# A change to a kernel

A Trainium2 kernel in Tile for eight cores. Each change is traced through the code before it is run; then its result is given, and at the end why.

## The reference

~~~python
import math
import jax, jax.numpy as jnp
from jax import lax
import numpy as np
D_MODEL = 1024
BATCH = 1
SEQ = 512
DEPTH = 2
HEAD_DIM = 64
A_GROUPS = ((128, 1), (512, 4), (2048, 16))
A_HEADS_PER_GROUP = 4
A_HEADS = A_HEADS_PER_GROUP * len(A_GROUPS)
A_WIDTH = A_HEADS * HEAD_DIM
B_HEADS = D_MODEL // HEAD_DIM
B_WIDTH = B_HEADS * HEAD_DIM
N_A = DEPTH // 2
N_B = DEPTH - N_A
D_FF = 2816
CONV_W = 3
ROPE_DIM = HEAD_DIM // 4
ROPE_THETA = 500000.0
BLK = 128
EPS = 1e-6
NEG = -1e30
kernel_name = "yoco_dilated_fox_convffn_trunk"
def rms_norm(x, g):
    x32 = x.astype(jnp.float32)
    y = x32 * lax.rsqrt(jnp.mean(x32 * x32, axis=-1, keepdims=True) + EPS)
    return (y * g.astype(jnp.float32)).astype(x.dtype)
def rope_tables(T):
    pos = jnp.arange(T, dtype=jnp.float32)
    inv = ROPE_THETA ** (-jnp.arange(0, ROPE_DIM, 2, dtype=jnp.float32) / ROPE_DIM)
    ang = pos[:, None] * inv[None, :]
    return jnp.cos(ang), jnp.sin(ang)
def apply_rope(t, cos, sin):
    half = ROPE_DIM // 2
    c = cos[None, :, None, :].astype(t.dtype)
    s = sin[None, :, None, :].astype(t.dtype)
    x1 = t[..., :half]
    x2 = t[..., half:ROPE_DIM]
    return jnp.concatenate([x1 * c - x2 * s, x2 * c + x1 * s, t[..., ROPE_DIM:]], axis=-1)
def banded_attention(q, k, v, n_back):
    N, L, H, D = q.shape
    nb = L // BLK
    qb = q.reshape(N, nb, BLK, H, D)
    kb = k.reshape(N, nb, BLK, H, D)
    vb = v.reshape(N, nb, BLK, H, D)
    def with_prev(t):
        prev = jnp.pad(t[:, :-1], ((0, 0), (1, 0), (0, 0), (0, 0), (0, 0)))
        return jnp.concatenate([prev, t], axis=2)
    kc, vc = with_prev(kb), with_prev(vb)
    s = jnp.einsum('nbqhd,nbkhd->nbhqk', qb, kc).astype(jnp.float32) * (D ** -0.5)
    rel = (jnp.arange(BLK)[:, None] + BLK) - jnp.arange(2 * BLK)[None, :]
    band = (rel >= 0) & (rel <= n_back)
    has_prev = (jnp.arange(nb)[:, None, None] > 0) | (jnp.arange(2 * BLK)[None, None, :] >= BLK)
    mask = band[None] & has_prev
    s = jnp.where(mask[None, :, None], s, NEG)
    m = jnp.max(s, axis=-1, keepdims=True)
    p = jnp.exp(s - m)
    l = jnp.sum(p, axis=-1, keepdims=True)
    o = jnp.einsum('nbhqk,nbkhd->nbqhd', (p / l).astype(v.dtype), vc)
    lse = (m + jnp.log(l))[..., 0]
    return o.reshape(N, L, H, D), lse.transpose(0, 1, 3, 2).reshape(N, L, H)
def dilated_mixer(xn, w_qkv, w_o, cos, sin):
    B, T, _ = xn.shape
    qkv = xn @ w_qkv
    q, k, v = jnp.split(qkv, 3, axis=-1)
    q = apply_rope(q.reshape(B, T, A_HEADS, HEAD_DIM), cos, sin)
    k = apply_rope(k.reshape(B, T, A_HEADS, HEAD_DIM), cos, sin)
    v = v.reshape(B, T, A_HEADS, HEAD_DIM)
    G = A_HEADS_PER_GROUP
    outs, lses = [], []
    for g, (window, r) in enumerate(A_GROUPS):
        L = T // r
        Lp = -(-L // BLK) * BLK
        def gather(t):
            t = t[:, :, g * G:(g + 1) * G].reshape(B, L, r, G, HEAD_DIM)
            t = t.transpose(0, 2, 1, 3, 4).reshape(B * r, L, G, HEAD_DIM)
            return jnp.pad(t, ((0, 0), (0, Lp - L), (0, 0), (0, 0)))
        o, lse = banded_attention(gather(q), gather(k), gather(v), window // r)
        o = o[:, :L].reshape(B, r, L, G, HEAD_DIM).transpose(0, 2, 1, 3, 4).reshape(B, T, G, HEAD_DIM)
        lse = lse[:, :L].reshape(B, r, L, G).transpose(0, 2, 1, 3).reshape(B, T, G)
        outs.append(o)
        lses.append(lse)
    alpha = jax.nn.softmax(jnp.stack(lses, axis=0), axis=0)
    o = jnp.concatenate([outs[g] * alpha[g][..., None].astype(outs[g].dtype)
                         for g in range(len(A_GROUPS))], axis=2)
    return o.reshape(B, T, A_WIDTH) @ w_o
def fox_mixer(xn, w_q, w_o, k, v, c):
    B, T, _ = xn.shape
    q = (xn @ w_q).reshape(B, T, B_HEADS, HEAD_DIM)
    c_t = c.transpose(0, 2, 1)
    scale = HEAD_DIM ** -0.5
    outs = []
    for i in range(T // BLK):
        q0, q1 = i * BLK, (i + 1) * BLK
        s = jnp.einsum('bqhd,bkhd->bhqk', q[:, q0:q1], k[:, :q1]).astype(jnp.float32) * scale
        s = s + (c_t[:, :, q0:q1, None] - c_t[:, :, None, :q1])
        causal = jnp.arange(q0, q1)[:, None] >= jnp.arange(q1)[None, :]
        s = jnp.where(causal, s, NEG)
        p = jax.nn.softmax(s, axis=-1).astype(v.dtype)
        outs.append(jnp.einsum('bhqk,bkhd->bqhd', p, v[:, :q1]))
    o = jnp.concatenate(outs, axis=1)
    return o.reshape(B, T, B_WIDTH) @ w_o
def conv_ffn(xn, w_up, cw, cb, w_down):
    a = xn @ w_up
    T = a.shape[1]
    ap = jnp.pad(a, ((0, 0), (CONV_W - 1, 0), (0, 0)))
    a = sum(ap[:, j:j + T] * cw[j] for j in range(CONV_W)) + cb
    gate, val = jnp.split(a, 2, axis=-1)
    return (jax.nn.gelu(gate, approximate=True) * val) @ w_down
def setup_float32(seed: int = 0) -> dict:
    key = jax.random.key(0)
    ks = jax.random.split(key, 14)
    def nrm(k, shape, fan_in):
        return jax.random.normal(k, shape, jnp.float32) * fan_in ** -0.5
    return {
        "x": jax.random.normal(ks[0], (BATCH, SEQ, D_MODEL), jnp.float32),
        "norm_gains": 1.0 + 0.05 * jax.random.normal(ks[1], (DEPTH, 4, D_MODEL), jnp.float32),
        "w_qkv_a": nrm(ks[2], (N_A, D_MODEL, 3 * A_WIDTH), D_MODEL),
        "w_o_a": nrm(ks[3], (N_A, A_WIDTH, D_MODEL), A_WIDTH),
        "w_q_b": nrm(ks[4], (N_B, D_MODEL, B_WIDTH), D_MODEL),
        "w_o_b": nrm(ks[5], (N_B, B_WIDTH, D_MODEL), B_WIDTH),
        "kv_norm": 1.0 + 0.05 * jax.random.normal(ks[6], (D_MODEL,), jnp.float32),
        "w_kvf": nrm(ks[7], (D_MODEL, 2 * B_WIDTH + B_HEADS), D_MODEL),
        "b_f": 3.0 + 0.5 * jax.random.normal(ks[8], (B_HEADS,), jnp.float32),
        "w_up": nrm(ks[9], (DEPTH, D_MODEL, 2 * D_FF), D_MODEL),
        "conv_w": nrm(ks[10], (DEPTH, CONV_W, 2 * D_FF), CONV_W),
        "conv_b": 0.01 * jax.random.normal(ks[11], (DEPTH, 2 * D_FF), jnp.float32),
        "w_down": nrm(ks[12], (DEPTH, D_FF, D_MODEL), D_FF),
    }
def reference_float32(x, norm_gains, w_qkv_a, w_o_a, w_q_b, w_o_b, kv_norm, w_kvf, b_f,
              w_up, conv_w, conv_b, w_down):
    B, T, _ = x.shape
    cos, sin = rope_tables(T)
    h = x
    k_sh = v_sh = c_sh = None
    for l in range(DEPTH):
        g = norm_gains[l]
        if l < N_A:
            mix = dilated_mixer(rms_norm(h, g[0]), w_qkv_a[l], w_o_a[l], cos, sin)
        else:
            if l == N_A:
                kvf = rms_norm(h, kv_norm) @ w_kvf
                k_sh = kvf[..., :B_WIDTH].reshape(B, T, B_HEADS, HEAD_DIM)
                v_sh = kvf[..., B_WIDTH:2 * B_WIDTH].reshape(B, T, B_HEADS, HEAD_DIM)
                log_f = jax.nn.log_sigmoid((kvf[..., 2 * B_WIDTH:] + b_f).astype(jnp.float32))
                c_sh = jnp.cumsum(log_f, axis=1)
            j = l - N_A
            mix = fox_mixer(rms_norm(h, g[0]), w_q_b[j], w_o_b[j], k_sh, v_sh, c_sh)
        h = h + rms_norm(mix, g[1])
        f = conv_ffn(rms_norm(h, g[2]), w_up[l], conv_w[l], conv_b[l], w_down[l])
        h = h + rms_norm(f, g[3])
    return h
_drawn_inputs = setup_float32
def setup_float32(seed=0):
    import zlib
    import numpy as np
    out = dict(_drawn_inputs(seed))
    spreads = {}
    factors = {'conv_b': 4.734}
    for name, (base, spread) in spreads.items():
        noise = np.random.default_rng([zlib.crc32(name.encode()), seed]).standard_normal(out[name].shape)
        drawn = base * np.exp(spread * noise) if base else spread * noise
        out[name] = __import__('jax').numpy.asarray(drawn.astype(out[name].dtype))
    for name, factor in factors.items():
        out[name] = (out[name] * factor).astype(out[name].dtype)
    return out
def setup_inputs():
    return {k: jnp.asarray(v).astype(jnp.bfloat16) for k, v in setup_float32(0).items()}
def reference(**inputs):
    out = reference_float32(**{k: v.astype(jnp.float32) for k, v in inputs.items()})
    return jax.tree.map(lambda v: v.astype(jnp.bfloat16), out)
~~~

## The kernel

This version passes the check below. Parts that the changes do not touch are left out, as marked.

~~~python
import numpy as np
import ml_dtypes
from concourse import bass, mybir
BF = mybir.dt.bfloat16
F32 = mybir.dt.float32
ACT = mybir.ActivationFunctionType
ALU = mybir.AluOpType
AX = mybir.AxisListType
P = 128
T = 512
D = 1024
KC = 8
TOK = 64
FF = 352
EPS = 1e-6
NEG = -1e30
GROUPS = [list(range(8))]
SUBS = ((0, 128), (128, 128), (256, 96))
def input_shard_spec():
    return {}
def _tables():
    u = np.arange(P)
# ... lines 23 to 26 left out
    for par in range(2):
        res = residues[par]
        for e in range(2):
            tq = 4 * u[:, None] + res[e]
            for b in range(4):
                tk = 4 * u[None, :] + res[b]
                ok = (tq - tk >= 0) & (tq - tk <= 128)
                masks[par, :, e, b * P:(b + 1) * P] = np.where(ok, 0.0, NEG)
            tk = 4 * u[None, :] + res[e]
            causal = tq >= tk
            masks[par, :, e, 512:640] = np.where(causal, 0.0, NEG)
            same = (tq % 16) == (tk % 16)
            masks[par, :, e, 640:768] = np.where(causal & same, 0.0, NEG)
        for b in range(4):
            ang = (4 * u + res[b]).astype(np.float32)[:, None] * inv[None, :]
            c, s = np.cos(ang), np.sin(ang)
            rope[par, :, b, 0] = np.concatenate([c, c], -1)
# ... lines 44 to 51 left out
    consts[:, 256:640] = 1.0
    consts[:, 640:768] = np.where(u[None, :] > u[:, None], NEG, 0.0)
    bf = ml_dtypes.bfloat16
    return masks.reshape(2, P, 1536).astype(bf), rope.reshape(2, P, 128), consts.astype(bf), sel.astype(bf)
def kernel(tc, ins, outs):
# ... lines 57 to 67 left out
    with ExitStack() as st:
        wp = st.enter_context(tc.sbuf_pool(name="wp", bufs=1))
        ps = st.enter_context(tc.psum_pool(name="ps", bufs=1))
        def psum(name, dtype=F32, banks=1):
            n = (512 if dtype == F32 else 1024) * banks
            return ps.tile([P, n], dtype, tag=f"ps{banks}", name=name, bufs=4 if banks == 1 else 2)
        def after(ins, fn):
            with tc.issue_after(ins.ins):
                return fn()
        EXPSET, GELUSET = "natural_log_exp_and_others", "gelu_apprx_tanh_and_others"
        nc.scalar.preload_act_table_set(EXPSET)
        ET = mybir.EngineType
        def warm(dst, n, rhs=None):
            rhs = utri if rhs is None else rhs
            w = rhs.shape[-1]
            for _ in range(n):
                nc.tensor.matmul(dst[:, 0:w], ident, rhs, start=True, stop=True, skip_group_check=True)
        def sb(shape, dtype, name):
            return wp.tile(shape, dtype, name=name)
# ... lines 87 to 89 left out
        nc.scalar.dma_start(out=cst[:], in_=consts_d[:, :])
        ident = cst[:, 0:128]
        utri = cst[:, 128:640]
        cmask = cst[:, 640:768]
# ... lines 94 to 97 left out
        xt_in = [wp.tile([P, D], BF, tag=f"xt{i}", name=f"x{i}") for i in range(4)]
        wqkv = sb([P, KC, 9, 64], BF, "wqkv")
        wq_src = ins["w_qkv_a"][0].rearrange("(c p) (q j f) -> p c q j f", p=P, q=9, j=4)
        def load_x(i):
            pp = par if i < 2 else 1 - par
            nc.sync.dma_start(out=xt_in[i][:], in_=xv[:, i % 2, bass.ds(pp, 1), :].rearrange("u o d -> u (o d)"))
        load_x(0)
        load_x(1)
        rope = sb([P, 4, 2, 16], F32, "rope")
        load_x(2)
        load_x(3)
        for k in range(KC):
            nc.sync.dma_start(out=wqkv[:, k], in_=wq_src[:, k, :, bass.ds(j, 1), :].rearrange("p q o f -> p q (o f)"))
        nc.sync.dma_start(out=rope[:].rearrange("p a b c -> p (a b c)"), in_=rope_d[bass.ds(par, 1)].rearrange("o p f -> p (o f)"))
        mask0 = sb([P, 2, 768], BF, "mask0")
        nc.sync.dma_start(out=mask0[:].rearrange("p a b -> p (a b)"), in_=masks_d[bass.ds(par, 1)].rearrange("o p f -> p (o f)"))
        xown = sb([TOK, D], BF, "xown")
        nc.sync.dma_start(out=xown[:], in_=x[bass.ds(pid * TOK, TOK), :])
        woAB = wp.tile([P, 8, D], BF, tag="big", bufs=2, name="woAB")
        woA, woB = woAB[:, 0:4], woAB[:, 4:8]
        woa = ins["w_o_a"][0].rearrange("(g j f) d -> g f j d", g=3, j=4)
        nc.sync.dma_start(out=woA[0:64], in_=woa[0])
        nc.sync.dma_start(out=woA[64:128], in_=woa[1])
        nc.sync.dma_start(out=woB[0:64], in_=woa[2])
        cw_in = sb([16, FF], BF, "cw_in")
        nc.sync.dma_start(out=cw_in[0:12], in_=ins["conv_w"].rearrange("l j (h f) -> (l j h) f", h=2)[:, bass.ds(pid * FF, FF)])
        nc.sync.dma_start(out=cw_in[12:16], in_=ins["conv_b"].rearrange("l (h f) -> (l h) f", h=2)[:, bass.ds(pid * FF, FF)])
        dep_on = [None]
        def late_dma(**kw):
            d = nc.sync.dma_start(**kw)
            if dep_on[0] is not None:
                tc.add_manual_dep(d.ins, dep_on[0].ins.name, mybir.DependencyInfo(mybir.DependencyClass.Sync, mybir.DependencyReason.DATA), reason="defer")
            return d
        wup, wdn = [], []
        def load_ffn(l):
            w = sb([P, KC, 2, FF], BF, f"wup{l}")
            src = ins["w_up"][l].rearrange("(c p) (g f) -> p c g f", p=P, g=2)
            for k in range(0, KC, 4):
                for g in range(2):
                    late_dma(out=w[:, k:k + 4, g], in_=src[:, k:k + 4, g, bass.ds(pid * FF, FF)])
            d = sb([P, 3, D], BF, f"wdn{l}")
            for s, (o, n) in enumerate(SUBS):
                late_dma(out=d[0:n, s], in_=ins["w_down"][l][bass.ds(pid * FF + o, n), :])
            wup.append(w)
            wdn.append(d)
        load_ffn(0)
        wk = sb([P, KC, P], BF, "wk")
# ... lines 145 to 148 left out
        wob = wp.tile([P, 8, D], BF, tag="big", bufs=2, name="wob")
        def load_layer1():
            late_dma(out=sel[:], in_=sel_d[bass.ds(pid, 1)].rearrange("o p f -> p (o f)"))
            kvf = ins["w_kvf"].rearrange("(c p) f -> p c f", p=P)
            late_dma(out=wv[:], in_=kvf[:, :, bass.ds(pid * P + D, P)])
            late_dma(out=wf[:], in_=kvf[:, :, 2 * D:2 * D + 16])
            late_dma(out=wk[:], in_=kvf[:, :, bass.ds(pid * P, P)])
            late_dma(out=wq[:], in_=ins["w_q_b"][0].rearrange("(c p) f -> p c f", p=P)[:, :, bass.ds(pid * P, P)])
            late_dma(out=bfb[:], in_=ins["b_f"].rearrange("(o f) -> o f", o=1).to_broadcast([P, 16]))
            dep_on[0] = None
        def load_layer1_rest():
            late_dma(out=wob[:], in_=ins["w_o_b"][0].rearrange("(c p) f -> p c f", p=P))
            load_ffn(1)
        onesD = sb([P, P], BF, "onesD")
        nc.vector.memset(onesD[:], 1.0 / D)
        pg = psum("pg", BF)
        nc.tensor.transpose(pg[:, 0:72], gains_in[:], ident[0:72, 0:72])
        gt = sb([P, 72], F32, "gt")
        nc.vector.tensor_copy(gt[:], pg[:, 0:72])
        def gain(l, n, k):
            i = (l * 4 + n) * 8 + k
            return gt[:, i:i + 1]
        def gain_row(l, n):
            i = (l * 4 + n) * 8
            return gt[:, i:i + 8]
        for k in range(KC):
            nc.vector.tensor_scalar(wqkv[:, k], wqkv[:, k], gain(0, 0, k), None, ALU.mult)
        rstd0 = sb([P, 4], F32, "rstd0")
        epst = sb([P, 1], F32, "epst")
        nc.vector.memset(epst[:], EPS)
        ssq0 = sb([P, 4], F32, "ssq0")
        sqj = sb([P, D], BF, "sqj")
        xT = wp.tile([P, KC, 4, P], BF, tag="xTt", name="xT")
        for i in range(4):
            nc.scalar.activation(sqj[:], xt_in[i][:], ACT.Square, accum_out=ssq0[:, i:i + 1])
            nc.scalar.activation(rstd0[:, i:i + 1], ssq0[:, i:i + 1], ACT.Ln, bias=epst[:], scale=1.0 / D)
            nc.scalar.activation(rstd0[:, i:i + 1], rstd0[:, i:i + 1], ACT.Exp, scale=-0.5)
            pt = psum("pt", BF)
            for k in range(KC):
                nc.tensor.transpose(pt[:, k * P:(k + 1) * P], xt_in[i][:, k * P:(k + 1) * P], ident)
            nc.vector.tensor_copy(xT[:, 0:4, i, :], pt[:, 0:512].rearrange("p (k t) -> p k t", k=4))
            nc.scalar.copy(xT[:, 4:8, i, :], pt[:, 512:1024].rearrange("p (k t) -> p k t", k=4))
        qk = sb([P, 2, 6, 64], BF, "qk")
        ko = sb([P, 2, 64], BF, "ko")
        v = [sb([P, 3, 64], BF, f"v{i}") for i in range(2)] + [sb([P, 1, 64], BF, f"v{i}") for i in (2, 3)]
        QKT = sb([P, 2, 4, P], BF, "QKT")
        KO = sb([64, 256], BF, "KO")
        def rope_apply(eng, r, i0, ni, n, name):
            t1 = sb([P, n, 16], F32, f"t1_{name}")
            t2 = sb([P, n, 16], F32, f"t2_{name}")
            if ni == 1:
                def tab(a, b, c):
                    return rope[:, i0, a, b:c].unsqueeze(1).to_broadcast([P, n, c - b])
            else:
                def tab(a, b, c):
                    return rope[:, i0:i0 + ni, a, b:c]
            eng.tensor_tensor(t1[:], r, tab(0, 0, 16), ALU.mult)
            eng.tensor_tensor(t2[:, :, 0:8], r[:, :, 8:16], tab(1, 0, 8), ALU.mult)
            eng.tensor_tensor(t2[:, :, 8:16], r[:, :, 0:8], tab(1, 8, 16), ALU.mult)
            eng.tensor_tensor(r, t1[:], t2[:], ALU.add)
        pqs = [psum("pq", banks=2) for _ in range(2)] + [psum("pqo") for _ in range(2)]
        with tc.manual_schedule(engines={ET.PE}):
            for k in range(KC):
                for i in (2, 3, 0, 1):
                    if i < 2:
                        nc.tensor.matmul(pqs[i][:, 0:384], xT[:, k, i, :], wqkv[:, k, 0:6, :], start=(k == 0), stop=(k == KC - 1))
                        nc.tensor.matmul(pqs[i][:, 512:704], xT[:, k, i, :], wqkv[:, k, 6:9, :], start=(k == 0), stop=(k == KC - 1))
                    else:
                        nc.tensor.matmul(pqs[i][:, 0:128], xT[:, k, i, :], wqkv[:, k, 3:7:3, :], start=(k == 0), stop=(k == KC - 1))
        def softmax_probs(S, heads, width, tagn, ncol):
            nm = wp.tile([P, 2], F32, tag="nm", bufs=4, name=f"nm{tagn}")
            S3 = S.rearrange("p (h w) -> p h w", h=heads)
            nc.vector.reduce_max(nm[:, 0:heads], S3[:, :, 0:width], axis=AX.X)
            nc.vector.tensor_scalar(nm[:, 0:heads], nm[:, 0:heads], -0.125, None, ALU.mult)
            pe = wp.tile([P, 1024], BF, tag="pe", bufs=3, name=f"pe{tagn}")
            pe3 = pe[:, 0:heads * ncol].rearrange("p (h w) -> p h w", h=heads)
            L = wp.tile([P, 2], F32, tag="L", bufs=4, name=f"L{tagn}")
            last = None
            dgs = []
            for hd in range(heads):
                last = nc.scalar.activation(pe3[:, hd, 0:width], S3[:, hd, 0:width], ACT.Exp, bias=nm[:, hd:hd + 1],
                                            scale=0.125, accum_out=L[:, hd:hd + 1])
                nc.vector.reciprocal(L[:, hd:hd + 1], L[:, hd:hd + 1])
                dg = wp.tile([P, P], BF, tag="dg", bufs=6, name=f"dg{tagn}{hd}")
                nc.vector.tensor_scalar(dg[:], ident, L[:, hd:hd + 1], None, ALU.mult)
                dgs.append(dg)
            return pe3, dgs
        def transpose_probs(dst, pe2, dg, blocks, tagn, eng):
            pT = psum(f"pT{tagn}")
            for n, b in enumerate(blocks):
                nc.tensor.matmul(pT[:, n * P:(n + 1) * P], pe2[:, b * P:(b + 1) * P], dg[:], start=True, stop=True)
            nb = len(blocks)
            src = pT[:, 0:nb * P].rearrange("p (b q) -> p b q", b=nb)
            if eng == 0:
                nc.vector.tensor_copy(dst, src)
            else:
                nc.scalar.copy(dst, src)
        PT0 = wp.tile([P, 2, 6, P], BF, tag="G", bufs=1, name="PT0")
        SA = [sb([P, 8, 32], BF, "SA0"), sb([64, 8, 32], BF, "SA1")]
        RA = [sb([P, 8, 32], BF, "RA0"), sb([64, 8, 32], BF, "RA1")]
        with tc.manual_schedule(engines={ET.PE, ET.DVE, ET.Activation}):
            for i in (2, 3):
                nc.vector.tensor_scalar(ko[:, i - 2, :], pqs[i][:, 0:64], rstd0[:, i:i + 1], None, ALU.mult)
            for i in range(2):
                nc.scalar.activation(qk[:, i].rearrange("p a b -> p (a b)"), pqs[i][:, 0:384], ACT.Copy, scale=rstd0[:, i:i + 1])
            rope_apply(nc.gpsimd, ko[:, :, 0:16], 2, 2, 2, "o")
            for i in (2, 3):
                nc.scalar.activation(v[i][:, 0, :], pqs[i][:, 64:128], ACT.Copy, scale=rstd0[:, i:i + 1])
            pto = psum("pto", BF)
            for i in range(2):
                rope_apply(nc.vector, qk[:, i, :, 0:16], i, 1, 6, f"{i}")
                pt = psum("ptq", BF)
                warm(pqs[2], 2)
                nc.tensor.transpose(pt[:, 0:128], qk[:, i, 0:2, :].rearrange("p a b -> p (a b)"), ident)
                nc.tensor.transpose(pt[:, 128:256], qk[:, i, 3:5, :].rearrange("p a b -> p (a b)"), ident)
                nc.tensor.transpose(pt[64:128, 256:384], qk[:, i, 2, :], ident)
                nc.tensor.transpose(pt[64:128, 384:512], qk[:, i, 5, :], ident)
                if i == 0:
                    for o in range(2):
                        nc.tensor.transpose(pto[0:64, o * P:(o + 1) * P], ko[:, o, :], ident)
                nc.vector.tensor_copy(QKT[:, i, 0:2].rearrange("p a b -> p (a b)"), pt[:, 0:256])
                nc.scalar.copy(QKT[64:128, i, 2:4].rearrange("p a b -> p (a b)"), pt[64:128, 256:512])
                if i == 0:
                    nc.scalar.copy(KO[:], pto[0:64, 0:256])
                nc.scalar.activation(v[i][:].rearrange("p a b -> p (a b)"), pqs[i][:, 512:704], ACT.Copy, scale=rstd0[:, i:i + 1])
            Ss = []
            nms = []
            for e in range(2):
                S = psum("S", banks=2)
                nc.tensor.matmul(S[:, 512:768], ident, mask0[:, e, 512:768], start=True, stop=False)
                nc.tensor.matmul(S[:, 512:640], QKT[64:128, e, 0], QKT[64:128, e, 1], start=False, stop=False)
                nc.tensor.matmul(S[:, 640:768], QKT[64:128, e, 2], QKT[64:128, e, 3], start=False, stop=True)
                nc.tensor.matmul(S[:, 0:512], ident, mask0[:, e, 0:512], start=True, stop=False)
                nc.tensor.matmul(S[:, 0:256], QKT[0:64, e, 0], QKT[0:64, :, 1, :], start=False, stop=False)
                nc.tensor.matmul(S[:, 256:512], QKT[0:64, e, 0], KO[:], start=False, stop=True)
                Ss.append(S)
            pes, Ls, dgs = [], [], []
            for e in range(2):
                nm = wp.tile([P, 4], F32, tag="nm", bufs=4, name=f"nma{e}")
                nc.vector.reduce_max(nm[:, 0:1], Ss[e][:, 512:768], axis=AX.X)
                nc.vector.reduce_max(nm[:, 1:2], Ss[e][:, 0:512], axis=AX.X)
                nc.vector.tensor_scalar(nm[:, 2:3], nm[:, 0:1], nm[:, 1:2], -0.125, ALU.max, ALU.mult)
                pe = wp.tile([P, 1024], BF, tag="pe", bufs=3, name=f"pea{e}")
                L = wp.tile([P, 2], F32, tag="L", bufs=4, name=f"La{e}")
                nc.scalar.activation(pe[:, 0:768], Ss[e][:, 0:768], ACT.Exp, bias=nm[:, 2:3], scale=0.125, accum_out=L[:, 0:1])
                pes.append(pe)
                Ls.append(L)
            O = psum("O", banks=2)
            warm(O, 7)
            for e in range(2):
                nc.vector.reciprocal(Ls[e][:, 0:1], Ls[e][:, 0:1])
                dg = wp.tile([P, P], BF, tag="dg", bufs=6, name=f"dga{e}")
                nc.vector.tensor_scalar(dg[:], ident, Ls[e][:, 0:1], None, ALU.mult)
                dgs.append(dg)
            pTs = []
            for e in range(2):
                for half in range(2):
                    pT = psum(f"pTa{e}{half}")
                    for n in range(3):
                        b = half * 3 + n
                        nc.tensor.matmul(pT[:, n * P:(n + 1) * P], pes[e][:, b * P:(b + 1) * P], dgs[e][:], start=True, stop=True)
                    (nc.scalar.copy if half == 0 else nc.vector.tensor_copy)(PT0[:, e, 3 * half:3 * half + 3], pT[:, 0:384].rearrange("p (b q) -> p b q", b=3))
                if e == 0:
                    warm(O, 2)
            for e in range(2):
                es = slice(e * P, (e + 1) * P)
                for b in range(4):
                    nc.tensor.matmul(O[0:64, es], v[b][:, 0, :], PT0[:, e, b, :], start=(b == 0), stop=(b == 3), skip_group_check=True)
                nc.tensor.matmul(O[64:128, es], v[e][:, 1, :], PT0[:, e, 4, :], start=True, stop=True, skip_group_check=True)
                nc.tensor.matmul(O[0:64, 512 + e * P:512 + (e + 1) * P], v[e][:, 2, :], PT0[:, e, 5, :], start=True, stop=True, skip_group_check=True)
                nc.vector.tensor_copy(SA[0][:, :, e * 16:(e + 1) * 16], O[:, es].rearrange("p (s u) -> p s u", s=8))
                nc.scalar.copy(SA[1][:, :, e * 16:(e + 1) * 16], O[0:64, 512 + e * P:512 + (e + 1) * P].rearrange("p (s u) -> p s u", s=8))
        def a2a(dst, src, pattern, **k):
            with tc.collective(replica_groups=GROUPS, shared_outs=[dst], sems=1) as cc:
                inc = cc.remote_dma_broadcast_einops(dst, src, remote_sem=cc.sems[0], **{k.get("kind", "rearrange"): pattern})
                cc.wait_inc(cc.sems[0], inc, acquire=[dst])
        with tc.collective(replica_groups=GROUPS, shared_outs=[RA[0][:], RA[1][:]], sems=2) as cc:
            incs = [cc.remote_dma_broadcast_einops(RA[a][:], SA[a][:], remote_sem=cc.sems[a], rearrange="R p S f -> S p R f") for a in range(2)]
            for a in range(2):
                cc.wait_inc(cc.sems[a], incs[a], acquire=[RA[a][:]])
        h = sb([P, KC, TOK], F32, "h")
        px = psum("px", BF)
        for k in range(KC):
            nc.tensor.transpose(px[:, k * TOK:(k + 1) * TOK], xown[:, k * P:(k + 1) * P], ident[0:TOK, 0:TOK])
        nc.vector.tensor_copy(h[:].rearrange("p k t -> p (k t)"), px[:, 0:512])
        pcw = psum("pcw", BF)
        cwt = sb([P, 3, 16], F32, "cwt")
        for s, (o, n) in enumerate(SUBS):
            nc.tensor.transpose(pcw[0:n, s * 16:(s + 1) * 16], cw_in[:, o:o + n], ident[0:16, 0:16])
            nc.vector.tensor_copy(cwt[0:n, s, :], pcw[0:n, s * 16:(s + 1) * 16])
        mix = psum("mix")
        with tc.manual_schedule(engines={ET.PE}):
            warm(mix, 7)
            for m in range(KC):
                for jj in range(4):
                    for a, w, kp in ((0, woA, P), (1, woB, 64)):
                        rhs = RA[a][:, 2 * jj:2 * jj + 2, :].rearrange("p r (e u) -> p u e r", e=2)
                        nc.tensor.matmul(mix[:, m * TOK:(m + 1) * TOK], w[0:kp, jj, m * P:(m + 1) * P], rhs,
                                         start=(jj == 0 and a == 0), stop=(jj == 3 and a == 1))
        last_exp = [None]
        def rstd_of(srcs, name):
            pm = psum(f"pm{name}")
            for q, src in enumerate(srcs):
                sq = wp.tile([P, 4, TOK], BF, tag="sq", bufs=4, name=f"sq{name}{q}")
                nc.scalar.activation(sq[:], src, ACT.Square)
                for k in range(4):
                    nc.tensor.matmul(pm[:, 0:TOK], onesD[:], sq[:, k, :], start=(q == 0 and k == 0), stop=(q == 1 and k == 3))
            r = wp.tile([P, TOK], F32, tag="rstd", bufs=2, name=f"rs{name}")
            nc.scalar.activation(r[:], pm[:, 0:TOK], ACT.Ln, bias=epst[:])
            last_exp[0] = nc.scalar.activation(r[:], r[:], ACT.Exp, scale=-0.5)
            return r
        def add_gather(src, l, n, name, g2=None):
            src3 = src.rearrange("p (k t) -> p k t", k=KC)
            halves = [slice(0, 4), slice(4, 8)]
            hb = wp.tile([P, KC, TOK], BF, tag="hb", bufs=2, name=f"hb{name}")
            mg = wp.tile([P, KC, TOK], F32, tag="mg", bufs=1, name=f"mg{name}")
            def g_b(row, ks):
                return row[:, ks].unsqueeze(2).to_broadcast([P, 4, TOK])
            if g2 is not None:
                g12 = wp.tile([P, KC], F32, tag="g12", bufs=2, name=f"g12{name}")
                hg = wp.tile([P, KC, TOK], F32, tag="hg", bufs=1, name=f"hg{name}")
                mgg = wp.tile([P, KC, TOK], F32, tag="mgg", bufs=1, name=f"mgg{name}")
                nc.vector.tensor_tensor(g12[:], gain_row(l, n), gain_row(*g2), ALU.mult)
                nc.gpsimd.tensor_tensor(hg[:], h[:], gain_row(*g2).unsqueeze(2).to_broadcast([P, KC, TOK]), ALU.mult)
                for ks in halves:
                    nc.vector.tensor_tensor(mgg[:, ks], src3[:, ks], g_b(g12, ks), ALU.mult)
            r = rstd_of([src3[:, ks] for ks in halves], name)
            for ks in halves:
                nc.vector.tensor_tensor(mg[:, ks], src3[:, ks], g_b(gain_row(l, n), ks), ALU.mult)
            rb = r[:].unsqueeze(1).to_broadcast([P, 4, TOK])
            for ks in halves:
                if g2 is not None:
                    nc.vector.tensor_tensor(mgg[:, ks], mgg[:, ks], rb, ALU.mult)
                    nc.vector.tensor_tensor(hb[:, ks], hg[:, ks], mgg[:, ks], ALU.add)
                else:
                    nc.vector.tensor_tensor(mg[:, ks], mg[:, ks], rb, ALU.mult)
                    last = nc.vector.tensor_tensor(hb[:, ks], h[:, ks], mg[:, ks], ALU.add)
            for ks in halves:
                if g2 is not None:
                    nc.vector.tensor_tensor(mg[:, ks], mg[:, ks], rb, ALU.mult)
                nc.vector.tensor_tensor(h[:, ks], h[:, ks], mg[:, ks], ALU.add)
            r2 = rstd_of([(h if g2 is not None else hb)[:, ks] for ks in halves], name + "n")
            XT = [wp.tile([P, 8, 4 * TOK], BF, tag=f"XT{q}", bufs=2, name=f"XT{name}{q}") for q in range(2)]
            R2 = wp.tile([P, 8, TOK], F32, tag="R2", bufs=2, name=f"R2{name}")
            with tc.collective(replica_groups=GROUPS, shared_outs=[XT[0][:], XT[1][:], R2[:]], sems=3) as cc:
                incs = []
                for q, (dst, sr) in enumerate(((XT[0], hb[:, 0:4].rearrange("p k t -> p (k t)")), (XT[1], hb[:, 4:8].rearrange("p k t -> p (k t)")), (R2, r2[:]))):
                    incs.append(cc.remote_dma_broadcast_einops(dst[:], sr, remote_sem=cc.sems[q], repeat="R p f -> S p R f"))
                for q, dst in enumerate((XT[0], XT[1], R2)):
                    cc.wait_inc(cc.sems[q], incs[q], acquire=[dst[:]])
            return XT, R2[:].rearrange("p r t -> p (r t)"), hb, r2
        def xt_k(XT, k):
            return XT[k // 4][:, :, (k % 4) * TOK:(k % 4 + 1) * TOK]
        first_up = [None]
        last_sr = [None]
        dgc = []
        for l in range(2):
            dg3 = sb([P, 3, P], BF, f"dgc{l}")
            n = SUBS[2][1]
            for jx in range(3):
                i = (l * 3 + jx) * 2 + 1
                nc.vector.tensor_scalar(dg3[0:n, jx, 0:n], ident[0:n, 0:n], cwt[0:n, 2, i:i + 1], None, ALU.mult)
            dgc.append(dg3)
        def ffn(l, XT, R2, token_major):
            G = wp.tile([P, 3, T], BF, tag="G", bufs=1, name=f"G{l}")
# ... lines 414 to 416 left out
            def up(key, ks):
                sx, half, (t0, t1) = key
                o, n = SUBS[sx]
                if key not in pus:
                    pus[key] = psum(f"pu{l}{sx}{half}{t0}")
                for k in ks:
                    rhs = xt_k(XT, k)[:, t0 // TOK:t1 // TOK]
                    mm = nc.tensor.matmul(pus[key][0:n, 0:t1 - t0], wup[l][:, k, half, o:o + n], rhs, start=(k == 0), stop=(k == KC - 1))
                return mm
            ap_t, gels, pcs = {}, {}, {}
            gi = [None]
            def conv(key):
                sx, half, (t0, t1) = key
# ... lines 430 to 434 left out
                if t0 == 0:
                    ap_t[sx, half] = wp.tile([P, T + 2], BF, tag="ap", bufs=3, name=f"ap{l}{sx}{half}")
                    nc.gpsimd.memset(ap_t[sx, half][:, 0:2], 0.0)
                ap = ap_t[sx, half]
                nc.vector.tensor_tensor(ap[0:n, 2 + t0:2 + t1], pus[key][0:n, 0:w], R2[0:n, t0:t1], ALU.mult)
                if (sx, half) == (2, 1):
                    pc = pcs[key] = psum(f"pc{l}{t0}")
# ... lines 442 to 444 left out
                else:
                    t, ta, tb = (wp.tile([P, T], BF, tag=f"cv{i}", bufs=2, name=f"cv{l}{sx}{half}{i}") for i in range(3))
                    nc.scalar.activation(t[0:n], ap[0:n, 2:T + 2], ACT.Copy, scale=cw[2])
                    nc.scalar.activation(ta[0:n], ap[0:n, 1:T + 1], ACT.Copy, scale=cw[1])
                    nc.vector.tensor_scalar(tb[0:n], ap[0:n, 0:T], cw[0], None, ALU.mult)
                    nc.vector.tensor_tensor(t[0:n], t[0:n], tb[0:n], ALU.add)
                    nc.vector.tensor_tensor(t[0:n], t[0:n], ta[0:n], ALU.add)
                    src = t
                if half == 0:
                    gels[sx] = wp.tile([P, T], BF, tag="gel", bufs=2, name=f"gel{l}{sx}")
                    gi[0] = nc.scalar.activation(gels[sx][0:n], src[0:n], ACT.Gelu_apprx_tanh, bias=cb)
                else:
                    nc.vector.scalar_tensor_tensor(G[0:n, sx, t0:t1], src[0:n, 0:w], cb, gels[sx][0:n, t0:t1], ALU.add, ALU.mult)
            SRs = [wp.tile([P, 8, 2, TOK], BF, tag="SR", bufs=4, name=f"SR{l}{ch}") for ch in range(4)]
            RRs = [wp.tile([P, 8, 2 * TOK], BF, tag="RR", bufs=4, name=f"RR{l}{ch}") for ch in range(4)]
            pds = {}
            def down(m, sxs):
                if m < 4:
                    if m // 2 not in pds:
                        pds[m // 2] = psum(f"pd{l}{m}", banks=2)
                    pd = pds[m // 2][:, (m % 2) * 512:(m % 2) * 512 + 512]
                else:
                    pd = psum(f"pd{l}{m}")[:, :]
                for sx in sxs:
                    n = SUBS[sx][1]
                    nc.tensor.matmul(pd, wdn[l][0:n, sx, m * P:(m + 1) * P], G[0:n, sx], start=(sx == 0), stop=(sx == 2))
                if sxs[-1] == 2:
                    src = pd.rearrange("p (s t) -> p s t", s=8)
                    if m % 2 == 0:
                        last_sr[0] = nc.vector.tensor_copy(SRs[m // 2][:, :, 0, :], src)
                    else:
                        nc.scalar.copy(SRs[m // 2][:, :, 1, :], src)
            with tc.manual_schedule(engines={mybir.EngineType.PE}):
                pus[order[0]] = psum(f"pu{l}first")
                warm(pus[order[0]], 9)
                up(order[0], range(0, 4))
                up(order[1], range(0, 4))
# ... lines 482 to 506 left out
            if not token_major:
                f = psum(f"f{l}")
                warm(f, 6)
            if token_major:
                f = [psum(f"f{l}{q}") for q in range(2)]
                with tc.manual_schedule(engines={mybir.EngineType.PE}):
                    for m in range(8):
                        for r in range(8):
                            nc.tensor.matmul(f[m // 4][0:TOK, (m % 4) * P:(m % 4 + 1) * P], RRs[m // 2][:, r, (m % 2) * TOK:(m % 2 + 1) * TOK], ident,
                                             start=(r == 0), stop=(r == 7), skip_group_check=True)
                return f
            with tc.manual_schedule(engines={mybir.EngineType.PE}):
                for ch in range(4):
                    for r in range(8):
                        nc.tensor.matmul(f[:, ch * 128:(ch + 1) * 128], ident, RRs[ch][:, r, :], start=(r == 0), stop=(r == 7), skip_group_check=True)
            return f
        XT, R2, _, _ = add_gather(mix[:, 0:512], 0, 1, "m0", (0, 2))
        f = ffn(0, XT, R2, False)
        dep_on[0] = first_up[0]
        load_layer1()
        def fold1():
            for w, g in ((wf, gt[:, 64:72]), (wv, gt[:, 64:72]), (wk, gt[:, 64:72]), (wq, gain_row(1, 0))):
                for k in range(KC):
                    nc.vector.tensor_scalar(w[:, k], w[:, k], g[:, k:k + 1], None, ALU.mult)
        with tc.issue_after(last_sr[0].ins):
            fold1()
        XT, R2, hb1, r1 = add_gather(f[:, 0:512], 0, 3, "e0")
        hn1 = sb([P, KC, TOK], BF, "hn1")
        nc.vector.tensor_tensor(hn1[:], hb1[:], r1[:].unsqueeze(1).to_broadcast([P, KC, TOK]), ALU.mult)
        pf = psum("pf")
        for k in range(KC):
# ... lines 538 to 540 left out
        nc.vector.tensor_tensor(fl[:], pf[0:TOK, 0:16], bfb[0:TOK], ALU.add)
        nc.vector.scalar_tensor_tensor(fa[:], fl[:], -1.0, fl[:], ALU.mult, ALU.max)
        nc.scalar.activation(fa[:], fa[:], ACT.Exp, scale=-1.0)
        nc.scalar.activation(fa[:], fa[:], ACT.Ln, bias=1.0)
        nc.vector.scalar_tensor_tensor(fl[:], fl[:], 0.0, fa[:], ALU.min, ALU.subtract)
# ... lines 546 to 553 left out
        CL = sb([16, 8, TOK], F32, "CL")
# ... lines 555 to 561 left out
        crow = sb([P, T], BF, "crow")
        nc.gpsimd.memset(crow[:], 0.0)
        clf = CL[:].rearrange("p r t -> p (r t)")
        nc.vector.tensor_copy(crow[0:16], clf)
        nc.vector.tensor_tensor(crow[32:48], clf, crow[0:16], ALU.subtract)
        V1 = sb([P, 4, P], BF, "V1")
        VT = sb([P, T], BF, "VT")
        pv = psum("pv")
        warm(pv, 8)
        for k in range(KC):
            first_pv = nc.tensor.matmul(pv[:, 0:T], wv[:, k, :], xt_k(XT, k), start=(k == 0), stop=(k == KC - 1))
# ... lines 573 to 589 left out
        SB = sb([P, 8, TOK], BF, "SB")
        RB = sb([P, 8, TOK], BF, "RB")
        o1 = psum("o1")
        def scores(i):
            W = (i + 1) * P
            S = psum(f"S1{i}", banks=2)
            for hd in range(2):
                hs = slice(hd * 64, (hd + 1) * 64)
                nc.tensor.matmul(S[:, hd * 512:hd * 512 + W], Q1[hs, i * P:(i + 1) * P], K1[hs, 0:W], start=True, stop=False)
            for hd in range(2):
                c0 = hd * 512
                nc.tensor.matmul(S[:, c0:c0 + W], sel[:, hd * P:(hd + 1) * P], crow[:, 0:W], start=False, stop=False)
                nc.tensor.matmul(S[:, c0 + i * P:c0 + W], ident, cmask, start=False, stop=True)
            return softmax_probs(S[:], 2, W, f"b{i}", 512)
        def values(i, pr):
            pe3, dgs = pr
            PT = wp.tile([P, 2, 4, P], BF, tag="PT", bufs=2, name=f"PT{i}")
            for hd in range(2):
                transpose_probs(PT[:, hd, 0:i + 1], pe3[:, hd], dgs[hd], range(i + 1), f"c{i}{hd}", hd)
            for hd in range(2):
                for b in range(i + 1):
                    nc.tensor.matmul(o1[hd * 64:(hd + 1) * 64, i * P:(i + 1) * P], V1[:, b, hd * 64:(hd + 1) * 64], PT[:, hd, b, :],
                                     start=(b == 0), stop=(b == i), skip_group_check=True)
            nc.vector.tensor_copy(SB[:, 2 * i:2 * i + 2, :], o1[:, i * P:(i + 1) * P].rearrange("p (s t) -> p s t", s=2))
# ... lines 614 to 622 left out
        mix = psum("mix1")
# ... lines 624 to 629 left out
        grow = wp.tile([TOK, D], BF, tag="xt2", name="grow")
        nc.scalar.dma_start(out=grow[:], in_=ins["norm_gains"][1, 3:4, :].to_broadcast([TOK, D]))
        hlo = sb([P, KC, TOK], BF, "hlo")
        hb2 = wp.tile([P, KC, TOK], BF, tag="hb", bufs=2, name="hb2")
        nc.gpsimd.tensor_copy(hb2[:], h[:])
        nc.gpsimd.tensor_tensor(hlo[:], h[:], hb2[:], ALU.subtract)
        tail = wp.tile([P, 2, D], F32, tag="xTt", name="tail")
# ... lines 637 to 652 left out
        orow = wp.tile([TOK, 2, 512], BF, tag="xt3", name="orow")
        oall = wp.tile([TOK, 2, 8, 512], BF, tag="big", bufs=2, name="oall")
# ... lines 655 to 664 left out
~~~

## The check

Each version is built for the chip and then run in the instruction-level simulator with its race detector on. The run must end, and the outputs must be finite and agree with the reference within bounds. A version can fail by a data race, a semaphore race, a deadlock, NaN or inf, wrong values, a read of memory that it has not written, or a refusal by the build. The simulator fills memory that was never written with NaN and refuses most reads of bytes that still belong to an earlier tile. Tile gives a tile its slot at its first write; tiles of one tag take their slots in the order in which the code first writes them, while other ready work may be reordered; a deadlock over slots is found when the kernel is built.

## Change 1, to the kernel above

~~~diff
--- before.py
+++ after.py
@@ -338,13 +338,13 @@
             nc.vector.tensor_copy(cwt[0:n, s, :], pcw[0:n, s * 16:(s + 1) * 16])
         mix = psum("mix")
         with tc.manual_schedule(engines={ET.PE}):
-            warm(mix, 7)
-            for m in range(KC):
-                for jj in range(4):
-                    for a, w, kp in ((0, woA, P), (1, woB, 64)):
+            warm(mix, 6)
+            for a, w, kp in ((0, woA, P), (1, woB, 64)):
+                for m in range(KC):
+                    for jj in range(4):
                         rhs = RA[a][:, 2 * jj:2 * jj + 2, :].rearrange("p r (e u) -> p u e r", e=2)
                         nc.tensor.matmul(mix[:, m * TOK:(m + 1) * TOK], w[0:kp, jj, m * P:(m + 1) * P], rhs,
-                                         start=(jj == 0 and a == 0), stop=(jj == 3 and a == 1))
+                                         start=(jj == 0 and a == 0), stop=(jj == 3 and a == 1), skip_group_check=True)
         last_exp = [None]
         def rstd_of(srcs, name):
             pm = psum(f"pm{name}")
~~~

### Trace

1. The diff has one hunk.
   - `warm(mix, 7)` becomes `warm(mix, 6)`: one fewer PE matmul into the PSUM tile `mix`.
   - The loop over `a, w, kp` moves from innermost to outermost, over `m` and `jj`. The operands stay `woA`/`woB`, `RA[0]`/`RA[1]`, and `mix[:, m*64:(m+1)*64]`.
   - `skip_group_check=True` is added. No tag, shape, semaphore or DMA changes.

2. Warm count. `warm` issues `matmul(dst[:, 0:w], ident, rhs, start=True, stop=True)` with `rhs = utri`, so w = 512 and each call writes all of `mix`. Six calls still write the tile first, with finite values. Nothing reads that result: the next matmul on the bank carries `start=True`. The count only shifts time on the PE queue.

3. Operand shapes and bounds. For a = 0, kp = 128: lhsT is `woA[0:128, jj, m*128:(m+1)*128]` and rhs is `RA[0][:, 2jj:2jj+2, :]`, rearranged to 128 partitions × 16·2·2 = 64 columns. For a = 1, kp = 64: `woB[0:64, ...]` against `RA[1]`, which has 64 partitions. jj = 3 reads ranks 6 and 7 of 8, and m = 7 writes columns 448:512. These are the same 64 instructions as before, only permuted, so every operand is legal.

4. Could `RA[0]` be read before it lands? The collective writes both and does `cc.wait_inc(cc.sems[a], incs[a], acquire=[RA[a][:]])` for each. The reads of `RA[0]` now come earlier than those of `RA[1]`, but each read follows the acquire of its own buffer, and Tile tracks that dependency. `manual_schedule` fixes the PE order only. `woA` and `woB` are filled by the earlier sync DMAs, also tracked. No read precedes its writer.

5. Where `mix` lives. `psum("mix")` is F32 with n = 512, so 2 KiB per partition: exactly one bank. The eight m groups are eight 64-column slices of that one bank, and each output covers 128 partitions, so all four quadrants.

6. Old order by hand. m = 0 ran (jj 0, a 0) with start, then seven more matmuls without it, ending with (jj 3, a 1) as stop. Only then did m = 1 start. A group was complete before the next `start` in the bank, so clearing its bits did no harm.

7. New order: does each group stay open while other groups start? `start=(jj == 0 and a == 0)` and `stop=(jj == 3 and a == 1)`.
   - a = 0, m = 0: jj 0 starts and writes columns 0:64; jj 1 to 3 add. The slice holds the sum over `woA`, with no stop yet.
   - a = 0, m = 1: jj 0 has `start=True` into the same bank and the same four quadrants. The Trainium skill's PSUM page says a first matmul clears the written bits over the whole 2 KiB bank on each quadrant touched, while leaving the data. Columns 0:64 keep their sum, but their bits are now clear. Columns 64:128 are overwritten and their bits set.
   - a = 0, m = 4: its start clears the bits of columns 0:256 again and sets those of 256:320.
   - a = 0, m = 7: its start clears everything else. After jj 3 only columns 448:512 have set bits.

8. Second pass. a = 1, m = 0, jj 0: `start` is False and the bits of columns 0:64 are clear, so by the same page the matmul overwrites and sets them. The `woA` sum there is lost; jj 1 to 3 then add on top. m = 1 to 6 go the same way. At m = 7 the bits are still set, so the `woB` part is added correctly. Result: `mix[:, 0:448]` holds only `woB @ RA[1]`, head group 2, and only `mix[:, 448:512]` holds all three groups.

9. Would something stop this earlier? The added `skip_group_check=True` switches off the check on open groups for these matmuls, and the PSUM page says such a clear gives no error. All writes are PE matmuls in program order and the bank's readers wait for them, so there is no collision or race. Every value is finite, so there is no NaN either.

10. Size of the error. `add_gather(mix[:, 0:512], 0, 1, "m0", (0, 2))` normalises `mix` and adds it to `h`. Seven of eight feature blocks miss two of three head groups, and the norm rescales what remains to unit size, so the error is of the order of the term itself and runs through both layers. Forecast: the build and the run should end, with finite outputs that differ from the reference on every schedule.

Verdict before the run: it gives wrong values (chance of passing: 4 in 100).

### Result

The version gave wrong values.

~~~text
AssertionError: relative error 9.455494e-01 > 2e-2
assert 0.945549367893564 < 0.02
~~~

## Trying a fix

Steps 7 and 8 found this fault: `start=(jj == 0 and a == 0)` is true for all eight `m`, while every slice of `mix` is still open. The relative error 9.455494e-01 against 2e-2 agrees with the size estimated in step 10. A repair has to start the bank only once.

~~~diff
--- before.py
+++ after.py
@@ -345,5 +345,5 @@
                         rhs = RA[a][:, 2 * jj:2 * jj + 2, :].rearrange("p r (e u) -> p u e r", e=2)
                         nc.tensor.matmul(mix[:, m * TOK:(m + 1) * TOK], w[0:kp, jj, m * P:(m + 1) * P], rhs,
-                                         start=(jj == 0 and a == 0), stop=(jj == 3 and a == 1), skip_group_check=True)
+                                         start=(m == 0 and jj == 0 and a == 0), stop=(jj == 3 and a == 1), skip_group_check=True)
         last_exp = [None]
         def rstd_of(srcs, name):
~~~

The single start at m = 0 clears the bits that `warm(mix, 6)` set over all 512 columns in all four quadrants. Each later slice then finds clear bits at jj = 0, a = 0, overwrites the warm data, and adds seven more products. The remaining risk is a checker that wants a start for each slice; `skip_group_check=True` already belongs to the change. No tile, space or count changes, so this weighs little. Chance of passing: 94 in 100.

The patched version passed the check.

The pass confirms that one `start` for the bank of `mix` is enough, with `warm(mix, 6)` and the outermost `a` loop kept. It does not show that the flag is needed; the patched version was not run on a chip. The patch cures the fault and gives up nothing of the change. The try's "while every slice of `mix` is still open" is false: at the `start` of `m`, only slices 0 to `m` - 1 are open. Its "has to start the bank only once" is too strict: on trn2, `mix` set to zero on the Vector engine after the warm matmuls, with no `start` on any of the eight groups, should give the same sums; that was not run.

## Why change 1 failed

The Trainium skill's PSUM page gives the rule: of groups open together in one bank and quadrant, only the first matmul issued there may clear the bits, and the groups must use disjoint columns. Before the change, `m` was the outermost loop, so each slice was finished before the next `start`. A chip would be harmed too: the page reports the overwrite as measured on trn2, with no error raised.

The trace in hindsight. The forecast was right, and steps 7 and 8 decided it. Recounted: 8 slices of 64 F32 columns are 512 columns, one 2 KiB bank, and seven of them, 0:448, lost a partial sum. Step 9's "switches off the check on open groups" rests on the flag's name: no version without the flag was run in the new order. The patched version keeps the earlier reads of `RA[0]` from step 4 and the smaller warm count from step 2, and passed, so neither of them was a fault in this check.

To carry over. When loops around accumulating matmuls are reordered, list for each PSUM bank and quadrant which groups are still open at every `start=True`; on trn2 a later start in that bank and quadrant makes the open group's next matmul overwrite its partial sum, and an added `skip_group_check=True` is a reason to do that count by hand.
